# A change to a kernel

A Trainium2 kernel in raw Bass. Each change is traced through the code before it is run; then its result is given, and at the end why.

## The inputs

From the reference program:

~~~python
D_MODEL = 1024
BATCH = 1
SEQ = 256
DEPTH = 2
CHUNK = 64
HEAD_DIM = 64
ATTN_WIDTH = D_MODEL // 2
RWKV_WIDTH = D_MODEL - ATTN_WIDTH
N_Q_HEADS = ATTN_WIDTH // HEAD_DIM
N_KV_HEADS = 2
GQA_GROUP = N_Q_HEADS // N_KV_HEADS
KV_WIDTH = N_KV_HEADS * HEAD_DIM
WINDOW = 128
WINDOW_CHUNKS = WINDOW // CHUNK
N_RWKV_HEADS = RWKV_WIDTH // HEAD_DIM
DECAY_LORA = max(32, int(round(1.8 * D_MODEL ** 0.5 / 32)) * 32)
AAA_LORA = max(32, int(round(1.8 * D_MODEL ** 0.5 / 32)) * 32)
GATE_LORA = max(32, int(round(0.6 * D_MODEL ** 0.8 / 32)) * 32)
RWKV_LNX_EPS = 64e-5
PEER_HEADS = 8
PEER_TOPK = 16
N_SUBKEYS = 128
N_EXPERTS = N_SUBKEYS * N_SUBKEYS
PEER_HALF = 128
PEER_TOKEN_BLOCK = 128
PLE_DIM = 256
NORM_EPS = 1e-6
NEG_INF = -1e30
OFF_Q = 0
OFF_K = OFF_Q + ATTN_WIDTH
OFF_V = OFF_K + KV_WIDTH
OFF_RWKV = OFF_V + KV_WIDTH
RWKV_IN = 3 * RWKV_WIDTH + DECAY_LORA + AAA_LORA + GATE_LORA
IN_WIDTH = OFF_RWKV + RWKV_IN
kernel_name = "hybrid_swa_rwkv7_peer_block"
~~~

The reference program's inputs, by name, type and shape:

~~~text
x: float32 [1, 256, 1024]
p: float32 [2, 1, 256, 256]
norm_mix: float32 [2, 1024]
w_in: float32 [2, 1024, 2592]
b_in: float32 [2, 2592]
attn_sinks: float32 [2, 8]
attn_out_norm: float32 [2, 512]
rwkv_mu: float32 [2, 1824]
rwkv_w0: float32 [2, 512]
rwkv_w_up: float32 [2, 64, 512]
rwkv_a0: float32 [2, 512]
rwkv_a_up: float32 [2, 64, 512]
rwkv_g_up: float32 [2, 160, 512]
rwkv_k_k: float32 [2, 512]
rwkv_k_a: float32 [2, 512]
rwkv_r_k: float32 [2, 8, 64]
rwkv_lnx_w: float32 [2, 512]
rwkv_lnx_b: float32 [2, 512]
w_out: float32 [2, 1024, 1024]
norm_ffn: float32 [2, 1024]
peer_wq: float32 [2, 1024, 2048]
peer_keys: float32 [2, 2, 128, 128]
peer_u: float32 [2, 16384, 1024]
peer_v: float32 [2, 16384, 1024]
norm_ple: float32 [2, 1024]
ple_proj: float32 [2, 256, 1024]
ple_gate: float32 [2, 1024, 1024]
norm_final: float32 [1024]
~~~

## The kernel

This version passes the check below. Parts that the changes do not touch are left out, as marked.

~~~python
from contextlib import ExitStack
import numpy as np
import concourse.bass as bass
from concourse import mybir
F32 = mybir.dt.float32
F32R = mybir.dt.float32r
F16 = mybir.dt.float16
U32 = mybir.dt.uint32
ALU = mybir.AluOpType
ACT = mybir.ActivationFunctionType
AX = mybir.AxisListType
P = 128
DEPTH, SEQ, D = 2, 256, 1024
TB = SEQ // P
KT = D // P
CHUNK, HD, NH, NKV = 64, 64, 8, 2
NCHUNK = SEQ // CHUNK
EPS, LNX_EPS = 1e-6, 64e-5
EXP_MINUS_HALF = float(np.exp(-0.5))
SLOPES = [float(2.0 ** (-8.0 * (h + 1) / NH)) for h in range(NH)]
RW_TILES, IN_TILES = 15, 21
QKV_TILES, T_K, T_V = 6, 4, 5
T_LORA, T_GATE = 12, 13
PH, TOPK, NSUB = 8, 16, 128
HC = 2 * PH
SLOTS = PH * TOPK
STARTS, WIDTHS = (0, 48, 80), (48, 32, 48)
NQ, WIDEST = len(WIDTHS), max(WIDTHS)
HELD = WIDTHS[0] + WIDTHS[1]
JOINT = NSUB - HELD
GROUP = 8
NGROUPS = SEQ // GROUP
REP = 8
GATE_UP = 2.0 ** 15
A_EXP, A_TOP, A_LOOP = 32, 44, 48
RING, SLABW = 4, 2048
S_IN, S_LORA, S_OUT, S_WQ, S_PEER, S_PLE, S_LAST, S_ALL = 0, 11, 12, 16, 24, 152, 156, 160
S_UV, S_VV = S_PEER + HELD // 2, S_PEER + HELD // 2 + JOINT
DEEP = 4
N_PRE, N_ALL = 45, 311
WQ_DVE = 4
N_EARLY = N_PRE - (HC - WQ_DVE)
POOL_WQ = HC - WQ_DVE
POOL_U = A_LOOP
POOL_ALL = POOL_WQ + POOL_U
DVE_U, DVE_V, DVE_ALL = HELD - POOL_U, 2 * NSUB - HELD, N_ALL - POOL_ALL
C_UV, C_VV = HELD, HELD + 2 * JOINT
C_GMIX, C_GFFN, C_GPLE, C_BIN, C_MU = 0, 8, 16, 24, 45
C_W0, C_A0, C_KK, C_KA, C_RK, C_LNW, C_LNB, C_AN, C_SINK, C_KEYS = 60, 64, 68, 72, 76, 80, 84, 88, 92, 100
NVEC = C_KEYS + 2 * NSUB
K_ID, K_ONES, K_PMASK, K_LMASK, K_EYE, K_RESET, K_DIST0, K_DIST1, K_IOTA, K_IOTA16 = 0, 128, 256, 384, 768, 832, 1088, 1216, 1472, 1600
NCONST = 1616
LEVELS = 6
PT_BANKS, AOT_BANKS = (3, 0, 1, 2, 3, 0), (2, 3)
def fills(layer, n):
    per_layer = S_ALL // RING - (1 if n % RING else 0)
    return layer * per_layer + n // RING + 1
def place_of(s):
    return s % HELD
def half(c):
    return slice(64 * c, 64 * c + 64)
def side(h, c):
    return (c + h) % 2
def skewed(h):
    return h // 2 if h % 2 == 0 else (h // 2 + 2) % 4
TOK_BANKS = (0, 4, 6)
PROD_BANKS = (0, 1, 2, 3, 4, 5, 6, 7)
SCAN_ORDER = (0, 1, 2, 3, 5, 4, 7, 6)
B_SA, B_Y, B_RHS, B_ST = 0, 2, 4, 6
def two_groups(g):
    order = []
    for i in range(4):
        order += [(4 * g + i, 0), (4 * g + 4 + i, 1)]
    for i in range(4):
        order += [(4 * g + i, 1), (4 * g + 4 + i, 0)]
    return order
class Tile:
    def __init__(self, layer, slab, half, count, low, by_pool):
        self.layer, self.slab, self.half, self.count, self.low, self.by_pool = layer, slab, half, count, low, by_pool
def projection_tile(layer, stage, k):
    slab, first = {"in": (S_IN, 0), "out": (S_OUT, IN_TILES), "wq": (S_WQ, IN_TILES + KT), "ple": (S_PLE, N_PRE)}[stage]
    peer = stage == "ple"
    by_pool = stage == "wq" and k >= WQ_DVE
    low = layer * POOL_ALL + k - WQ_DVE if by_pool else layer * DVE_ALL + first + k + (DVE_U + DVE_V - POOL_WQ) * peer
    return Tile(layer, slab + k // 2, k % 2, layer * N_ALL + first + k + 2 * NSUB * peer, low, by_pool)
def hybrid_encoder(nc, x, w_slabs, peer_slabs, vecs, consts, p_t, g_final, out):
    with ExitStack() as ctx:
        def sem(name):
            return ctx.enter_context(nc.semaphore(name))
        first = (nc.sbuf_base + 31) // 32 * 8
        def place(name, at, shape, dt=F32):
            return nc.alloc_sbuf_tensor_at(name, [P] + shape, dt, offset=4 * (first + at))
        xres = place("xres", 0, [TB, D])
        hTh = place("hTh", 2048, [KT, SEQ], F32R)
        hTl = place("hTl", 4096, [KT, SEQ], F32R)
        ring = place("ring", 6144, [RING, SLABW])
        cst = place("cst", 14336, [NCONST])
        gate_sum = place("gate_sum", 16016, [WIDTHS[1], GROUP])
        vec = place("vec", 16400, [DEPTH, NVEC])
        pTh = place("pTh", 17120, [DEPTH, 2, SEQ], F32R)
        pTl = place("pTl", 18144, [DEPTH, 2, SEQ], F32R)
        stat = place("stat", 19168, [256])
        M = 19424
        high = place("high", M, [DEEP, D], F32R)
        low = place("low", M + DEEP * D, [DEEP, D], F32R)
        R = M + 8192
        zeros = place("zeros", R + 25088, [P])
        iota_half = place("iota_half", R + 25216, [NSUB], F16)
        praw = place("praw", R + 24064, [DEPTH, 2, SEQ])
        xn = place("xn", R, [TB, D])
        gfin = place("gfin", R + 6144, [D])
# ... lines 112 to 126 left out
        PX = (place("PX0", M + 4096, [TB * NH, CHUNK]), place("PX1", M + 7168, [TB * NH, CHUNK]))
        X = place("X", R + 9216, [TB * NH, CHUNK])
        XS = place("XS", R + 10240, [TB * NH, CHUNK])
        XT = place("XT", R + 21504, [TB * NH, CHUNK])
# ... lines 131 to 150 left out
        ST = place("ST", R + 20480, [2, 4, HD])
# ... lines 152 to 155 left out
        GA = place("GA", R, [HELD, SEQ])
        WH = place("WH", R + 20480, [2, SEQ], F32R)
        WL = place("WL", R + 20992, [2, SEQ], F32R)
# ... lines 159 to 179 left out
        PS = ctx.enter_context(nc.psum_tensor("PS", [P, 8, 512], F32))
# ... lines 181 to 197 left out
        filled = [sem(f"filled{i}") for i in range(RING)]
        part_hi, low_dve, low_pool, part_used = (sem(n) for n in ("part_hi", "low_dve", "low_pool", "part_used"))
        zeros_made = sem("zeros_made")
        sumsq, rms, xn_ready, xT_ps, hT_hi, hT_lo = (sem(n) for n in ("sumsq", "rms", "xn_ready", "xT_ps", "hT_hi", "hT_lo"))
        x_ready, out_ps, gate_ps = (sem(n) for n in ("x_ready", "out_ps", "gate_ps"))
        bq_ready, in_evac, r_mixed, r_scaled, mixed = (sem(n) for n in ("bq_ready", "in_evac", "r_mixed", "r_scaled", "mixed"))
        vtA_ps, vtA_ready, sc_ps, lg_made, nm_ready, p_ready = (sem(n) for n in ("vtA_ps", "vtA_ready", "sc_ps", "lg_made", "nm_ready", "p_ready"))
        pT_ps, pT_ready, pv_ps, ao_ready, ao_ssq, ao_ms, ao_rms, ao_normed, aoT_ps, yTa_hi, yTa_ready = (
            sem(n) for n in ("pT_ps", "pT_ready", "pv_ps", "ao_ready", "ao_ssq", "ao_ms", "ao_rms", "ao_normed", "aoT_ps", "yTa_hi", "yTa_ready"))
        lora_in, lora_ps, gates_ready, g_ready = (sem(n) for n in ("lora_in", "lora_ps", "gates_ready", "g_ready"))
        kk_ready = sem("kk_ready")
        sqk_ready, kss_ps, kss_max, knorm, rn_ps, csum_ready, decay_ready = (
            sem(n) for n in ("sqk_ready", "kss_ps", "kss_max", "knorm", "rn_ps", "csum_ready", "decay_ready"))
        rk_ready, bonus_ps, bonus_ready, bkt_ready, tok_ps, tok_ready = (
            sem(n) for n in ("rk_ready", "bonus_ps", "bonus_ready", "bkt_ready", "tok_ps", "tok_ready"))
        prod_ps, prod_ready, prod_raw, kprod_ready, m_ps, xm_ready, px_ready, xpt_ps, x_ps, x_made, xs_ps, xs_made = (
            sem(n) for n in ("prod_ps", "prod_ready", "prod_raw", "kprod_ready", "m_ps", "xm_ready", "px_ready", "xpt_ps", "x_ps", "x_made", "xs_ps", "xs_made"))
        rhs_ps, rhs_ready, sa_ps, sa_ready, y_ps, y_ready, st_ps, st_ready, wend_ready = (
            sem(n) for n in ("rhs_ps", "rhs_ready", "sa_ps", "sa_ready", "y_ps", "y_ready", "st_ps", "st_ready", "wend_ready"))
        yc_ready, ysq_ready, yv_ready, ystd, yn_ready, yT_ps, yg_ready, yTr_hi, yTr_ready = (
            sem(n) for n in ("yc_ready", "ysq_ready", "yv_ready", "ystd", "yn_ready", "yT_ps", "yg_ready", "yTr_hi", "yTr_ready"))
        q_ready, psc_ps, psc_ready = (sem(n) for n in ("q_ready", "psc_ps", "psc_ready"))
        bd_ready, bexp_ready, slot_ready, slot_ps, slot_T = (sem(n) for n in ("bd_ready", "bexp_ready", "slot_ready", "slot_ps", "slot_T"))
        parts_made, repeated = sem("parts_made"), sem("repeated")
        is_i2_made, hots_made, spread_ps, gates_summed, gated = (sem(n) for n in ("is_i2_made", "hots_made", "spread_ps", "gates_summed", "gated"))
        ga_ready, w_hi, w_lo, peer_ps = (sem(n) for n in ("ga_ready", "w_hi", "w_lo", "peer_ps"))
        sgm_ready, ple_sum = (sem(n) for n in ("sgm_ready", "ple_sum"))
        out_ready, out_done = sem("out_ready"), sem("out_done")
        dve_step, act_step, pool_step = sem("dve_step"), sem("act_step"), sem("pool_step")
        block = ctx.enter_context(nc.Block())
        def raw(slab, part):
            return ring[:, slab % RING, part * D:(part + 1) * D]
        c0 = [N_ALL * L + N_PRE for L in range(DEPTH)]
# ... lines 231 to 234 left out
        def _(sp):
# ... lines 236 to 238 left out
            def load(layer, n, src):
                sp.dma_start(ring[:, n % RING, :], src).then_inc(filled[n % RING], 16)
            def wait_free(L, n):
# ... lines 242 to 246 left out
                elif before < S_LORA:
                    sp.wait_ge(low_dve, projection_tile(Lb, "in", min(2 * before + 1, IN_TILES - 1)).low + 1)
                elif before < S_WQ:
                    sp.wait_ge(low_dve, projection_tile(Lb, "out", 2 * (before - S_OUT) + 1).low + 1)
                elif before < S_PEER:
                    tile = projection_tile(Lb, "wq", 2 * (before - S_WQ) + 1)
                    sp.wait_ge(low_pool if tile.by_pool else low_dve, tile.low + 1)
                elif before >= S_PLE:
                    sp.wait_ge(low_dve, projection_tile(Lb, "ple", 2 * (before - S_PLE) + 1).low + 1)
                else:
                    sp.wait_ge(low_dve, v0[L] + DVE_V - 2 * (S_PLE - 1 - before))
            for L in range(DEPTH):
# ... lines 259 to 279 left out
                with sp.Fori(0, (S_PLE - S_VV) // RING - 1) as i:
                    for j in range(RING):
                        sp.wait_ge(low_dve, v0[L] + 2 * JOINT + 2 * (RING * i + j) + 2)
                        load(L, j, peer_slabs[L, RING * i + (j + S_VV - S_PEER + RING)])
                for n in range(S_PLE, S_LAST + 1):
# ... lines 285 to 298 left out
            def link(ins):
                steps[0] += 1
                ins.then_inc(pool_step, 1)
                pool.wait_ge(pool_step, steps[0])
            def norm(r):
                for tb in range(TB):
                    pool.wait_ge(sumsq, TB * r + tb + 1)
                    link(pool.tensor_scalar(rstd[:, tb:tb + 1], ssq[:, tb:tb + 1], EPS, None, ALU.add))
                    pool.tensor_tensor(rstd[:, tb:tb + 1], rstd[:, tb:tb + 1], minus_half, ALU.pow).then_inc(rms, 1)
# ... lines 308 to 326 left out
                def split_tile(half, place, count, j):
                    pool.wait_ge(part_hi, count + 1)
                    b = (c0[L] + j) % DEEP
                    pool.tensor_tensor(low[:, b], ring[:, place, half * D:(half + 1) * D], high[:, b].bitcast(F32), ALU.subtract).then_inc(low_pool, 1)
# ... lines 331 to 336 left out
        def _(act):
            steps = [0]
            def link(ins):
                steps[0] += 1
                ins.then_inc(act_step, 1)
                act.wait_ge(act_step, steps[0])
            def split(tile):
                if tile.count >= DEEP:
                    act.wait_ge(part_used, tile.count - DEEP + 1)
                act.wait_ge(filled[tile.slab % RING], 16 * fills(tile.layer, tile.slab))
                act.copy(high[:, tile.count % DEEP], raw(tile.slab, tile.half)).then_inc(part_hi, 1)
# ... lines 348 to 361 left out
            for L in range(DEPTH):
                V = vec[:, L]
                def early():
                    if L:
                        for k in range(1, 3):
                            split(projection_tile(L, "in", k))
                    else:
                        split(projection_tile(L, "in", 0))
                        act.wait_ge(in_v, 16)
# ... lines 371 to 376 left out
                def exps(tb):
                    act.wait_ge(nm_ready, TB * L + tb + 1)
                    lg = lg1 if tb else lg0
                    for h in range(NH):
                        c = tb * NH + h
                        act.activation(lg[:, h], lg[:, h], ACT.Exp, bias=anm[:, c:c + 1], accum_out=arow[:, c:c + 1])
                    act.activation(asink[:, tb * NH:(tb + 1) * NH], asink[:, tb * NH:(tb + 1) * NH], ACT.Exp).then_inc(p_ready, 1)
                def evacuate_pT(n):
                    act.wait_ge(pT_ps, 6 * L + n + 1)
                    src = PS[:, PT_BANKS[n]]
                    if n < 2:
                        act.copy(PT0[:, 4 * n:4 * n + 4], src.rearrange("p (a b) -> p a b", a=4)).then_inc(pT_ready, 1)
                    else:
                        act.copy(PT1[:, 2 * (n - 2):2 * (n - 1)], src.rearrange("p (a c b) -> p a c b", a=2, c=2)).then_inc(pT_ready, 1)
# ... lines 391 to 449 left out
                def token_order(n):
                    act.wait_ge(tok_ps, 2 * (3 * L + n + 1))
                    act.copy((vtok, btok, ktok)[n][:], PS[:, TOK_BANKS[n]:TOK_BANKS[n] + 2]).then_inc(tok_ready, 1)
# ... lines 453 to 463 left out
                def second_copies(n0):
                    act.wait_ge(xs_ps, n0 + 2)
                    act.copy(pair(XS, 0), PS[:, 4:6, 0:4 * CHUNK]).then_inc(xs_made, 2)
                for lv in range(LEVELS - 1):
                    n0 = 4 * ((LEVELS - 1) * L + lv)
                    for g in (0, 2):
                        act.wait_ge(x_ps, n0 + g + 2)
                        act.copy(pair(X, g), PS[:, g:g + 2, 0:4 * CHUNK]).then_inc(x_made, 2)
                        if g == 0:
                            second_copies(n0)
# ... lines 474 to 477 left out
                def square(c):
                    act.wait_ge(yc_ready, NCHUNK * L + c + 1)
                    act.activation(quarter(ysq, c), quarter(yc, c), ACT.Square, scale=HD ** -0.5).then_inc(ysq_ready, 1)
                def root(c):
                    act.wait_ge(yv_ready, NCHUNK * L + c + 1)
                    act.activation(gvar[:, 4 * c:4 * c + 4], gvar[:, 4 * c:4 * c + 4], ACT.Sqrt).then_inc(ystd, 1)
# ... lines 484 to 495 left out
                for n in range(2):
                    split(projection_tile(L, "out", 4 + n))
                    act.wait_ge(yg_ready, 2 * L + n + 1)
                    act.copy(hTh[:, 4 + 2 * n:6 + 2 * n], ytmp[:, 2 * n:2 * n + 2]).then_inc(yTr_hi, 1)
                for k in range(6, KT):
                    split(projection_tile(L, "out", k))
                for k in range(2):
                    split(projection_tile(L, "wq", k))
                def rest():
                    for k in range(2, 4):
                        split(projection_tile(L, "wq", k))
                norm(3 * L + 1, V[:, C_GFFN:C_GFFN + KT], rest)
                act.activation(stat[:, 152:153], minus_half, ACT.Gelu)
                def split_tile(count, j, place, half, fill):
                    act.wait_ge(part_used, c0[L] + count - DEEP + 1)
                    act.wait_ge(filled[place], fill)
                    act.copy(high[:, (c0[L] + j) % DEEP], ring[:, place, half * D:(half + 1) * D]).then_inc(part_hi, 1)
                def split_u(i, j):
                    split_tile(8 * i + j, j, j // 2 % RING, j % 2, 16 * fills(L, S_PEER + j // 2) + 16 * i)
                def scores_out(m):
                    act.wait_ge(psc_ps, HC * L + m + 1)
                    act.copy(sc[:, :, m], PS[:, m % 4, 0:SEQ].rearrange("p (a b) -> p a b", a=TB)).then_inc(psc_ready, 1)
                for m in range(HC):
                    tile = projection_tile(L, "wq", m)
                    act.wait_ge(part_used, tile.count + 1)
                    act.copy(qT[:, m], PS[:, 4 + m % 4, 0:SEQ]).then_inc(q_ready, 1)
                    if m + 4 < HC:
# ... lines 523 to 527 left out
                scores_out(HC - 1)
                def gelu(place, j):
                    act.activation(GA[:, bass.ds(place, 1)], PS[:, 6 + j % 2:7 + j % 2, 0:SEQ], ACT.Gelu).then_inc(ga_ready, 1)
                def split_uv(i, j, v):
                    split_tile(2 * RING * i + (C_UV + 2 * j + v), 2 * j + v, j % RING, v, 16 * fills(L, S_UV + j) + 16 * i)
                def split_vv(i, j):
                    split_tile(8 * i + (C_VV + j), j, j // 2 % RING, j % 2, 16 * fills(L, S_VV + j // 2) + 16 * i)
                def split_w(s, place, j, v_before):
                    act.wait_ge(part_used, c0[L] + 1 + v_before)
                    act.copy(WH[:, j % 2:j % 2 + 1], GA[:, bass.ds(place, 1)]).then_inc(w_hi, 1)
                g0 = NGROUPS * NQ * L
                def repeat(g, group, b):
                    if L or not isinstance(g, int) or g > 1:
                        act.wait_ge(hots_made, g0 - 1 + g)
                    tokens = bass.ds(GROUP * group, GROUP)
                    act.copy(repeats[:, b], decoded[:, :, tokens].unsqueeze(3).broadcast_to([P, 4, GROUP, REP])).then_inc(repeated, 1)
# ... lines 544 to 555 left out
                        act.wait_ge(bd_ready, TB * (L + 1))
                        act.activation(slot[:, 2], slot[:, 2], ACT.Exp).then_inc(bexp_ready, 1)
                    if e == A_TOP:
                        act.wait_ge(parts_made, L + 1)
                        repeat(0, 0, 0)
                        repeat(1, 1, 1)
                for e in range(A_LOOP, HELD):
                    if e < HELD - 4:
                        split_u((e + DEEP) // 8, (e + DEEP) % 8)
                    else:
                        split_uv(0, (e - HELD + 4) // 2, (e - HELD + 4) % 2)
                    gelu(e, e)
                    repeat(e - A_LOOP + 2, (e - A_LOOP + 2) % NGROUPS, e % 2)
                act.wait_ge(gated, NGROUPS * (NQ * L + 1))
                split_w(0, 0, 0, 0)
                def step(i, j, s, spreading=True):
                    act.wait_ge(w_lo, NSUB * L + 1 + s)
                    split_uv(i, j + 2, 0)
                    gelu(s, j)
                    split_w(s + 1, s + 1, j + 1, C_UV + 2 * s - 1)
                    split_uv(i, j + 2, 1)
                    if spreading:
                        repeat(s + (NGROUPS + 2), (s + 2) % NGROUPS if isinstance(s, int) else s + 2, j % 2)
                with act.Fori(0, NGROUPS // RING - 1) as i:
                    for j in range(RING):
                        step(i, j, RING * i + j)
                for s in range(NGROUPS - RING, JOINT - 2):
                    step(s // RING, s % RING, s, s < NGROUPS)
                for s in range(JOINT - 2, JOINT):
                    act.wait_ge(w_lo, NSUB * L + 1 + s)
                    act.wait_ge(part_used, c0[L] + C_UV + 2 * s + 1)
                    gelu(s, s)
                    if s + 1 == STARTS[1]:
                        act.wait_ge(gated, NGROUPS * (NQ * L + 2))
                    split_w(s + 1, s + 1, s + 1, C_UV + 2 * s - 1)
                    for n in ((0,), (1, 2))[s - JOINT + 2]:
                        split_vv(0, n)
                def late(n, i, j, place, more=True, again=False):
                    split_w(n, place, j + 1, C_VV - 1 + n)
                    if more:
                        split_vv(i, j + 3)
                    if again:
                        repeat(n + (2 * NGROUPS + 2), n + 2, j % 2)
                with act.Fori(0, NGROUPS // 8 - 1) as i:
                    for j in range(8):
                        late(8 * i + j, i, j, 8 * i + (j + JOINT + 1), again=True)
                for n in range(NGROUPS - 8, NGROUPS):
# ... lines 603 to 613 left out
                for k in range(KT):
                    act.wait_ge(xT_ps, 4 * (3 * L + 2) + k // 2 + 1)
                    act.activation(hTh[:, k], PS[:, k // 2, (k % 2) * SEQ:(k % 2 + 1) * SEQ], ACT.Identity, scale=V[:, C_GPLE + k:C_GPLE + k + 1]).then_inc(hT_hi, 1)
                norm(3 * L + 2, None)
                for k in range(5, 10):
                    split(projection_tile(L, "ple", k))
                act.activation(ahead, minus_half, ACT.Sigmoid)
                for n in range(4):
# ... lines 622 to 625 left out
                    else:
                        act.wait_ge(part_used, projection_tile(L, "ple", KT + 1).count + 1)
                    act.wait_ge(rms, TB * (3 * L + 2) + n // 2 + 1)
                    act.activation(sgm[:, n // 2, (n % 2) * 512:(n % 2 + 1) * 512], PS[:, n], ACT.Sigmoid, scale=rstd[:, n // 2:n // 2 + 1]).then_inc(sgm_ready, 1)
            norm(3 * DEPTH, None)
        @block.vector
        def _(dve):
            steps = [0]
            def link(ins):
                steps[0] += 1
                ins.then_inc(dve_step, 1)
                dve.wait_ge(dve_step, steps[0])
            def split(tile):
                dve.wait_ge(part_hi, tile.count + 1)
                b = tile.count % DEEP
                dve.tensor_tensor(low[:, b], raw(tile.slab, tile.half), high[:, b].bitcast(F32), ALU.subtract).then_inc(low_dve, 1)
            def norm(r, gain, meanwhile=None):
                for tb in range(TB):
                    dve.wait_ge(rms, TB * r + tb + 1)
                    dve.tensor_scalar(xn[:, tb], xres[:, tb], rstd[:, tb:tb + 1], None, ALU.mult).then_inc(xn_ready, 1)
                if meanwhile:
                    meanwhile()
                transposed_lows(r, gain)
            def transposed_lows(r, gain):
                for k in range(KT):
                    dve.wait_ge(hT_hi, KT * r + k // 2 * 2 + 2)
                    dve.scalar_tensor_tensor(hTl[:, k], PS[:, k // 2, (k % 2) * SEQ:(k % 2 + 1) * SEQ], gain[:, k:k + 1],
                                             hTh[:, k].bitcast(F32), ALU.mult, ALU.subtract).then_inc(hT_lo, 1)
            def bc(col, n):
                return col.unsqueeze(2).broadcast_to([P, col.shape[1], n])
            for L in range(DEPTH):
                V = vec[:, L]
                def early():
                    if L:
                        split(projection_tile(L, "in", 1))
                    else:
                        split(projection_tile(L, "in", 0))
                        dve.wait_ge(in_v, 16)
# ... lines 664 to 676 left out
                def logits(tb, h0, h1, banks):
                    nk = P * (tb + 1)
                    dist = cst[:, K_DIST1:K_DIST1 + nk] if tb else cst[:, K_DIST0:K_DIST0 + nk]
                    for h in range(h0, h1):
                        at, per = (h - h0) * nk, 512 // nk
                        src = PS[:, banks[(h - h0) // per], at % 512:at % 512 + nk]
                        ins = dve.scalar_tensor_tensor((lg1 if tb else lg0)[:, h], dist, -SLOPES[h], src, ALU.mult, ALU.add)
                    ins.then_inc(lg_made, 1)
                def maxima(tb):
                    c = slice(tb * NH, (tb + 1) * NH)
                    link(dve.tensor_reduce(amax[:, c], (lg1 if tb else lg0)[:], AX.X, ALU.max))
                    link(dve.tensor_tensor(amax[:, c], amax[:, c], sinks, ALU.max))
                    dve.tensor_scalar(anm[:, c], amax[:, c], -1.0, None, ALU.mult)
                    dve.tensor_tensor(asink[:, c], sinks, amax[:, c], ALU.subtract).then_inc(nm_ready, 1)
# ... lines 691 to 774 left out
                def product(n):
                    dve.wait_ge(prod_ps, 8 * L + n + 1)
                    s, q = 8 * (n // 2 % 2) + n % 2, n // 4
                    dve.tensor_tensor(prods[:, s:s + 7:2, 2 * q:2 * q + 2].rearrange("p s j b -> p s (j b)"),
                                      PS[:, PROD_BANKS[n]].rearrange("p (s b) -> p s b", s=4), pm, ALU.mult).then_inc(prod_ready, 1)
# ... lines 780 to 794 left out
                def second_copies(lv):
                    dve.wait_ge(xs_ps, 4 * ((LEVELS - 1) * L + lv) + 4)
                    dve.tensor_copy(pair(XS, 2), PS[:, 6:8, 0:4 * CHUNK]).then_inc(xs_made, 2)
# ... lines 798 to 891 left out
                def split_tile(count, j, place, half):
                    dve.wait_ge(part_hi, c0[L] + 1 + count)
                    b = (c0[L] + j) % DEEP
                    dve.tensor_tensor(low[:, b], ring[:, place, half * D:(half + 1) * D], high[:, b].bitcast(F32), ALU.subtract).then_inc(low_dve, 1)
                def top16(rows, values, vals, idx):
                    first, second = slice(0, 8), slice(8, 16)
# ... lines 898 to 942 left out
                def one_hots(g, b, chunk):
                    if L or not isinstance(g, int) or g > 1:
                        dve.wait_ge(spread_ps, g0 - 1 + g)
                    dve.wait_ge(repeated, g0 + 1 + g)
                    start, width = STARTS[chunk], WIDTHS[chunk]
                    iotas = iota_half[:].rearrange("p (a c) -> p a c", c=REP)
                    dve.tensor_tensor(is_i2[:, b, :, 0:width].rearrange("p t (a c) -> p t a c", c=REP),
                                      iotas[:, start // REP:(start + width) // REP].unsqueeze(1).broadcast_to([P, GROUP, width // REP, REP]),
                                      repeats[:, b, 1].unsqueeze(2).broadcast_to([P, GROUP, width // REP, REP]), ALU.is_equal).then_inc(is_i2_made, 1)
                    dve.tensor_tensor(hot1[:, b].rearrange("p t (a c) -> p t a c", c=REP),
                                      iotas.unsqueeze(1).broadcast_to([P, GROUP, NSUB // REP, REP]),
                                      repeats[:, b, 0].unsqueeze(2).broadcast_to([P, GROUP, NSUB // REP, REP]), ALU.is_equal)
                    dve.wait_ge(is_i2_made, g0 + 1 + g)
                    dve.tensor_tensor(hot2[:, b, :, :, 0:width].rearrange("p q t (a c) -> p q t a c", c=REP),
                                      is_i2[:, b, :, 0:width].rearrange("p t (a c) -> p t a c", c=REP).unsqueeze(1).broadcast_to([P, 2, GROUP, width // REP, REP]),
                                      repeats[:, b, 2:4].unsqueeze(3).broadcast_to([P, 2, GROUP, width // REP, REP]), ALU.mult).then_inc(hots_made, 1)
                def apply_gates(g, group, b, chunk):
                    start, width = place_of(STARTS[chunk]), WIDTHS[chunk]
                    acts = GA[:, start:start + width, bass.ds(GROUP * group, GROUP)]
                    if chunk == 1:
                        dve.wait_ge(gates_summed, NGROUPS * (L - 1) + 1 + g)
                        dve.scalar_tensor_tensor(acts, acts, 1 / GATE_UP, gate_sum[:], ALU.mult, ALU.mult).then_inc(gated, 1)
                    else:
                        dve.wait_ge(spread_ps, g0 + 1 + g)
                        dve.scalar_tensor_tensor(acts, acts, 1 / GATE_UP, PS[:, 4 + b, 0:GROUP * width].rearrange("p (t i) -> p i t", t=GROUP), ALU.mult, ALU.mult).then_inc(gated, 1)
                def sum_gates(g, b):
                    dve.wait_ge(spread_ps, g0 + 1 + g)
                    dve.tensor_reduce(gate_sum[:], PS[:, 4 + b].rearrange("p (t q i) -> p i t q", t=GROUP, q=2), AX.X, ALU.add).then_inc(gates_summed, 1)
                def split_w(s, place, j):
                    dve.wait_ge(w_hi, NSUB * L + 1 + s)
                    dve.tensor_tensor(WL[:, j % 2:j % 2 + 1], GA[:, bass.ds(place, 1)], WH[:, j % 2:j % 2 + 1].bitcast(F32), ALU.subtract).then_inc(w_lo, 1)
                def split_uv(s, j, v):
                    split_tile(2 * s + (C_UV + v), 2 * j + v, j % RING, v)
                def split_vv(n, j):
                    split_tile(n + C_VV, j, j // 2 % RING, j % 2)
                def split_u(e):
                    split_tile(e, e, e // 2 % RING, e % 2)
                one_hots(0, 0, 0)
                for e in range(POOL_U, POOL_U + 2):
                    split_u(e)
                dve.wait_ge(ga_ready, NSUB * L + STARTS[1])
                def first_chunk(g, b, last=False):
                    one_hots(g + 1, (b + 1) % 2, int(last))
                    apply_gates(g, g, b, 0)
                for e in range(A_LOOP, HELD):
                    if e < HELD - 2:
                        split_u(e + 2)
                    first_chunk(e - A_LOOP, e % 2, e == HELD - 1)
                split_uv(0, 0, 0)
                split_uv(0, 0, 1)
                split_w(0, 0, 0)
                def step(s, j, group, chunk, last=False):
                    one_hots(s + (NGROUPS + 1), (j + 1) % 2, chunk + last)
                    split_uv(s + 1, j + 1, 0)
                    sum_gates(s + NGROUPS, j % 2)
                    split_uv(s + 1, j + 1, 1)
                    apply_gates(s + NGROUPS, group, j % 2, chunk)
                    split_w(s + 1, s + 1, j + 1)
                dve.wait_ge(ga_ready, NSUB * L + STARTS[2])
                with dve.Fori(0, NGROUPS // RING - 1) as i:
                    for j in range(RING):
                        step(RING * i + j, j, RING * i + j, 1)
                for s in range(NGROUPS - RING, NGROUPS):
                    step(s, s % RING, s, 1, s == NGROUPS - 1)
                for s in range(NGROUPS, JOINT - 1):
                    split_uv(s + 1, s % RING + 1, 0)
                    split_uv(s + 1, s % RING + 1, 1)
                    split_w(s + 1, s + 1, s + 1)
                split_vv(0, 0)
                split_w(JOINT, JOINT, JOINT)
                dve.wait_ge(ga_ready, NSUB * (L + 1))
                def last_chunk(n, j, place, last=False):
                    split_vv(n + 1, j + 1)
                    if not last:
                        one_hots(n + (2 * NGROUPS + 1), (j + 1) % 2, 2)
                    apply_gates(n + 2 * NGROUPS, n, j % 2, 2)
                    split_w(n + (JOINT + 1), place, j + 1)
                with dve.Fori(0, NGROUPS // 8 - 1) as i:
                    for j in range(8):
                        last_chunk(8 * i + j, j, 8 * i + (j + JOINT + 1))
                for j in range(8):
                    n = NGROUPS - 8 + j
                    last_chunk(n, j, place_of(n + JOINT + 1), j == 7)
                with dve.Fori(NGROUPS // 8, HELD // 8 - 1) as i:
                    for j in range(8):
# ... lines 1028 to 1060 left out
        def _(pe):
# ... lines 1062 to 1075 left out
            def keep_warm(bank, n):
                for _ in range(n):
                    mm(PS[:, bank].rearrange("p (a b) -> p a b", a=4), nil, nil512, start=True, stop=True)
            def channel_rows(tile, dst, norm=None):
                pe.wait_ge(low_pool if tile.by_pool else low_dve, tile.low + 1)
                b, n = tile.count % DEEP, 0
                for k in range(KT):
                    if norm is not None:
                        pe.wait_ge(hT_lo, KT * norm + k + 1)
                    ks = slice(k * P, (k + 1) * P)
                    for w, h in ((high, hTh), (high, hTl), (low, hTh)):
                        ins = mm(dst, w[:, b, ks], h[:, k], start=n == 0, stop=n == 3 * KT - 1)
                        n += 1
                ins.then_inc(part_used, 1)
            def token_rows(L, stage, k0, hi, lo, ktiles, bank0, norm=None, first=True, last=True):
                for k in range(ktiles):
                    tile = projection_tile(L, stage, k0 + k)
                    pe.wait_ge(low_dve, tile.low + 1)
                    if norm is not None:
                        pe.wait_ge(hT_lo, KT * (norm + 1))
                    b = tile.count % DEEP
                    for tb in range(TB):
                        for c, (h, w) in enumerate(((hi, high), (hi, low), (lo, high))):
                            for s in range(2):
                                ins = mm(PS[:, bank0 + 2 * tb + s], h[:, k, tb * P:(tb + 1) * P], w[:, b, s * 512:(s + 1) * 512],
                                         start=first and k == 0 and c == 0, stop=last and k == ktiles - 1 and c == 2)
                    ins.then_inc(part_used, 1)
            def block_after_block(L, stage, k0, hi, lo, done):
                tiles = [projection_tile(L, stage, k0 + k) for k in range(2)]
                pe.wait_ge(low_dve, tiles[1].low + 1)
                for n in range(4):
                    rows, cols = slice(n // 2 * P, (n // 2 + 1) * P), slice(n % 2 * 512, (n % 2 + 1) * 512)
# ... lines 1108 to 1119 left out
            for L in range(DEPTH):
                V = vec[:, L]
                norm(3 * L)
                def scores(tb, h0, h1, banks):
                    nk = P * (tb + 1)
                    for h in range(h0, h1):
                        r = slice(64 * (h // 4), 64 * (h // 4) + 64)
                        at, per = (h - h0) * nk, 512 // nk
                        ins = mm(PS[:, banks[(h - h0) // per], at % 512:at % 512 + nk], aT[r, h % 4, tb * P:(tb + 1) * P], aT[r, T_K, 0:nk],
                                 start=True, stop=True)
                    ins.then_inc(sc_ps, 1)
# ... lines 1131 to 1204 left out
                def gate_products(t):
                    for n in range(2):
                        at = 512 * (n + 1) + t * P
                        ins = mm(PS[:, 2 + t // 2, (t % 2) * SEQ:(t % 2 + 1) * SEQ], w[:, at:at + P], xg_s[:, n], start=n == 0, stop=n == 1)
                    if t == 3:
                        ins.then_inc(lora_ps, 1)
# ... lines 1211 to 1221 left out
                def token_order(n, src):
                    for c in range(NCHUNK):
                        for h in range(NH):
                            o, r = c // 2 * 256 + h // 2 * HD, half(h % 2)
                            ins = mm(PS[half(side(h, c)), TOK_BANKS[n] + h % 2, o:o + HD], src[r, h // 2, 64 * c:64 * c + 64], ident[r, r], start=True, stop=True)
                            if c == NCHUNK - 1 and h >= NH - 2:
                                ins.then_inc(tok_ps, 1)
# ... lines 1229 to 1238 left out
                def chunk_products(q, u):
                    for i in range(4):
                        for odd, c in ((0, 0), (1, 0), (0, 1), (1, 1)):
                            h, r = 2 * i + odd, half(odd)
                            ins = mm(PS[half(side(h, c)), PROD_BANKS[4 * q + 2 * u + odd], i * P:(i + 1) * P],
                                     (bt, kt)[q][r, i, u * P + 64 * c:u * P + 64 * c + 64], ar[r, i, u, :, half(c)], start=True, stop=True)
                            if i == 3 and c == 1:
                                ins.then_inc(prod_ps, 1)
# ... lines 1247 to 1257 left out
                def columns(s):
                    return slice(CHUNK * (s % 4), CHUNK * (s % 4 + 1))
                def scan(bank, c, left, right, start, stop, done=None):
                    for n, h in enumerate(SCAN_ORDER):
                        o = (skewed(h) % 2) * HD
                        out = half(h % 2) if bank == B_ST else half(side(h, c))
                        ins = mm(PS[out, bank + skewed(h) // 2, o:o + HD], left(h), right(h), start=start and h // 2 % 2 == 0, stop=stop,
                                 skip_group_check=True)
                        if done is not None and n >= 6:
                            ins.then_inc(done, 1)
# ... lines 1268 to 1273 left out
                def values(c):
                    scan(B_RHS, c, product(2, c), token(vtok, c), True, c == 0, None if c else rhs_ps)
                def new_state(c):
                    scan(B_ST, c, token(ktok, c), token(vtok, c), True, False)
                ends_group = lambda g, s, c: (s, c) in ((4 * g + 3, 1), (4 * g + 7, 0))
                x0 = 4 * (LEVELS - 1) * L
                def level_product(i):
                    for g in (0, 2):
                        pe.wait_ge(x_made, 4 * i + (x0 + g + 2))
                        mm(PS[:, g, 0:CHUNK], nil, nil[:, 0:CHUNK], start=True, stop=True)
                        for s, c in two_groups(g):
                            ins = mm(PS[half(1 - c), s // 4, columns(s)], Mone[half(c), s], X[half(c), s], start=True, stop=True)
                            if ends_group(g, s, c):
                                ins.then_inc(m_ps, 1)
                for g in (0, 2):
                    pe.wait_ge(prod_raw, 4 * L + g + 2)
                    pe.wait_ge(xm_ready, 8 * L + g + 2)
                    for s, c in two_groups(g):
                        ins = mm(PS[half(c), s // 4, columns(s)], XT[half(c), s], ident[half(c), half(c)], start=True, stop=True)
                        if ends_group(g, s, c):
                            ins.then_inc(x_ps, 1)
                        ins = mm(PS[half(1 - c), 4 + s // 4, columns(s)], ident[half(c), half(c)], XT[half(c), s], start=True, stop=True)
                        if ends_group(g, s, c):
                            ins.then_inc(xs_ps, 1)
                with pe.Fori(0, LEVELS - 2) as i:
                    level_product(i)
                    for g in (0, 2):
                        pe.wait_ge(px_ready, 4 * i + (x0 + g + 2))
                        mm(PS[:, g, 0:CHUNK], nil, nil[:, 0:CHUNK], start=True, stop=True)
                        for s, c in two_groups(g):
                            o = half(1 - c)
                            ins = mm(PS[half(c), s // 4, columns(s)], XS[o, s], PX[L][o, s], start=True, stop=True)
                            if ends_group(g, s, c):
                                ins.then_inc(x_ps, 1)
                            ins = mm(PS[o, 4 + s // 4, columns(s)], PX[L][o, s], XS[o, s], start=True, stop=True)
                            if ends_group(g, s, c):
                                ins.then_inc(xs_ps, 1)
                level_product(LEVELS - 2)
                pe.wait_ge(prod_ready, 4 * (L + 1))
                pe.wait_ge(kprod_ready, 2 * (L + 1))
                pe.wait_ge(xs_made, x0 + 4 * (LEVELS - 1))
                values(0)
                new_state(0)
                for g in (0, 2):
                    pe.wait_ge(px_ready, x0 + 4 * (LEVELS - 2) + g + 2)
                    for s, c in two_groups(g):
                        ins = mm(PS[half(c), s // 4, columns(s)], PX[L][half(1 - c), s], XS[half(1 - c), s], start=True, stop=True)
                        if ends_group(g, s, c):
                            ins.then_inc(xpt_ps, 1)
                pe.wait_ge(xm_ready, 8 * (L + 1))
                for c in range(NCHUNK):
                    if c:
# ... lines 1326 to 1340 left out
                def transpose_y(tb, done=None):
                    pe.wait_ge(yn_ready, NCHUNK * L + 2 * tb + 2)
                    for h in (0, 2, 4, 6, 1, 3, 5, 7):
                        for c in (2 * tb, 2 * tb + 1):
                            r, t = half(side(h, c)), h // 2
                            o = (c % 2) * 256 + skewed(h) * HD
                            ins = mm(PS[half(h % 2), 4 + c % 2, t * P + tb * CHUNK:t * P + (tb + 1) * CHUNK], yc[r, tb, o:o + HD], ident[r, r], start=True, stop=True)
                            if done is not None and h == 7:
                                ins.then_inc(done, 1)
# ... lines 1350 to 1360 left out
                def key_scores(m):
                    pe.wait_ge(q_ready, HC * L + m + 1)
                    if m >= 4:
                        pe.wait_ge(psc_ready, HC * L + m - 3)
                    keys = V[:, C_KEYS + (m % 2) * NSUB:C_KEYS + (m % 2 + 1) * NSUB]
                    for tb in range(TB):
                        ins = mm(PS[:, m % 4, tb * P:(tb + 1) * P], qT[:, m, tb * P:(tb + 1) * P], keys, start=True, stop=True)
                    ins.then_inc(psc_ps, 1)
# ... lines 1369 to 1374 left out
                key_scores(HC - 1)
                pe.wait_ge(psc_ready, HC * (L + 1))
                for n in range(4):
                    mm(PS[:, n].rearrange("p (a b) -> p a b", a=4), nil, nil512, start=True, stop=False, skip_group_check=True)
                g0 = NGROUPS * NQ * L
                def hidden(e, j, b, second=False, by_dve=False):
                    if second:
                        pe.wait_ge(low_dve, v0[L] + 1 + 2 * (e - HELD))
                    elif by_dve:
                        pe.wait_ge(low_dve, d0[L] + 1 + (e - POOL_U))
                    else:
                        pe.wait_ge(low_pool, u0[L] + 1 + e)
                    if L or not isinstance(e, int) or e > 1:
                        pe.wait_ge(ga_ready, NSUB * L - 1 + e)
                    b, n = (c0[L] + b) % DEEP, 0
                    for k in range(KT):
                        ks = slice(k * P, (k + 1) * P)
                        for u, h in ((high, hTh), (high, hTl), (low, hTh)):
                            ins = mm(PS[:, 6 + j % 2, 0:SEQ], u[:, b, ks], h[:, k], start=n == 0, stop=n == 3 * KT - 1)
                            n += 1
                    ins.then_inc(part_used, 1)
                def spread(g, b, chunk):
                    width = WIDTHS[chunk]
                    pe.wait_ge(hots_made, g0 + 1 + g)
                    if L or not isinstance(g, int) or g > 1:
                        pe.wait_ge(gated, g0 - 1 + g)
                    for t in range(GROUP):
                        if chunk == 1:
                            at = 2 * t * width
                            ins = mm(PS[:, 4 + b, at:at + 2 * width], hot1[:, b, t], hot2[:, b, :, t, 0:width], start=True, stop=True)
                            continue
# ... lines 1406 to 1408 left out
                def spend(e, j, b, low_sem, low_count):
                    pe.wait_ge(low_sem, low_count)
                    pe.wait_ge(w_lo, NSUB * L + 1 + e)
                    b = (c0[L] + b) % DEEP
                    for tb in range(TB):
                        for w, v in ((WH, high), (WH, low), (WL, high)):
                            for s in range(2):
                                ins = mm(PS[:, 2 * tb + s], w[:, j % 2, tb * P:(tb + 1) * P], v[:, b, s * 512:(s + 1) * 512],
                                         start=False, stop=False, skip_group_check=True)
                    ins.then_inc(part_used, 1)
                for e in range(4):
                    hidden(e, e, e)
# ... lines 1421 to 1492 left out
def lay_out(a):
    f = np.float32
    A, RW = 768, 1824
    w_in, b_in = np.asarray(a["w_in"]), np.asarray(a["b_in"])
    q_order = np.concatenate([np.concatenate([np.arange(HD) + HD * t, np.arange(HD) + HD * (t + 4)]) for t in range(4)])
    def in_tiles(m):
        pad = np.zeros(m.shape[:-1] + (RW_TILES * P - RW,), f)
        return np.concatenate([m[..., q_order], m[..., 512:A], m[..., A:A + RW], pad], -1)
    def column_slabs(w):
        n = w.shape[1] // P
        s = w.reshape(KT, P, n, P).transpose(2, 1, 0, 3).reshape(n, P, D)
        if n % 2:
            s = np.concatenate([s, np.zeros((1, P, D), f)])
        return s.reshape(-1, 2, P, D).transpose(0, 2, 1, 3).reshape(-1, P, SLABW)
    def row_slabs(w):
        return w.reshape(-1, 2, P, D).transpose(0, 2, 1, 3).reshape(-1, P, SLABW)
    def cols(v):
        return v.reshape(-1, P).T
    slabs, vecs, peer = [], [], []
    for L in range(DEPTH):
# ... lines 1513 to 1538 left out
def kernel(**inputs):
# ... lines 1540 to 1543 left out
    for name, v in lay_out(inputs).items():
        v = np.ascontiguousarray(v)
        arrays[f"in_{name}"] = v
        args.append(nc.dram_tensor(f"in_{name}", v.shape, mybir.dt.from_np(v.dtype), kind="ExternalInput").ap())
    out = nc.dram_tensor("out", (P, TB, D), F32, kind="ExternalOutput").ap()
# ... lines 1549 to 1552 left out
~~~

## The check

Each version is built for the chip and then run in the instruction-level simulator with its race detector on. The run must end, and the outputs must be finite and agree with the reference within bounds. A version can fail by a data race, a semaphore race, a deadlock, NaN or inf, wrong values, a read of memory that it has not written, or a refusal by the build. The simulator fills memory that was never written with NaN and refuses most reads of bytes that still belong to an earlier tile.

## Change 1, to the kernel above

~~~diff
--- before.py
+++ after.py
@@ -93,6 +93,7 @@
         xres = place("xres", 0, [TB, D])
         hTh = place("hTh", 2048, [KT, SEQ], F32R)
         hTl = place("hTl", 4096, [KT, SEQ], F32R)
+        hT = place("hT", 2048, [2, KT, SEQ], F32R)
         ring = place("ring", 6144, [RING, SLABW])
         cst = place("cst", 14336, [NCONST])
         gate_sum = place("gate_sum", 16016, [WIDTHS[1], GROUP])
@@ -210,8 +211,8 @@
             sem(n) for n in ("sqk_ready", "kss_ps", "kss_max", "knorm", "rn_ps", "csum_ready", "decay_ready"))
         rk_ready, bonus_ps, bonus_ready, bkt_ready, tok_ps, tok_ready = (
             sem(n) for n in ("rk_ready", "bonus_ps", "bonus_ready", "bkt_ready", "tok_ps", "tok_ready"))
-        prod_ps, prod_ready, prod_raw, kprod_ready, m_ps, xm_ready, px_ready, xpt_ps, x_ps, x_made, xs_ps, xs_made = (
-            sem(n) for n in ("prod_ps", "prod_ready", "prod_raw", "kprod_ready", "m_ps", "xm_ready", "px_ready", "xpt_ps", "x_ps", "x_made", "xs_ps", "xs_made"))
+        h_summed, prod_ps, prod_ready, prod_raw, kprod_ready, m_ps, xm_ready, px_ready, xpt_ps, x_ps, x_made, xs_ps, xs_made = (
+            sem(n) for n in ("h_summed", "prod_ps", "prod_ready", "prod_raw", "kprod_ready", "m_ps", "xm_ready", "px_ready", "xpt_ps", "x_ps", "x_made", "xs_ps", "xs_made"))
         rhs_ps, rhs_ready, sa_ps, sa_ready, y_ps, y_ready, st_ps, st_ready, wend_ready = (
             sem(n) for n in ("rhs_ps", "rhs_ready", "sa_ps", "sa_ready", "y_ps", "y_ready", "st_ps", "st_ready", "wend_ready"))
         yc_ready, ysq_ready, yv_ready, ystd, yn_ready, yT_ps, yg_ready, yTr_hi, yTr_ready = (
@@ -568,10 +569,13 @@
                     repeat(e - A_LOOP + 2, (e - A_LOOP + 2) % NGROUPS, e % 2)
                 act.wait_ge(gated, NGROUPS * (NQ * L + 1))
                 split_w(0, 0, 0, 0)
+                def gelu_sum(s):
+                    act.wait_ge(h_summed, JOINT * L + 1 + s)
+                    act.activation(GA[:, bass.ds(s, 1)], GA[:, bass.ds(s, 1)], ACT.Gelu).then_inc(ga_ready, 1)
                 def step(i, j, s, spreading=True):
                     act.wait_ge(w_lo, NSUB * L + 1 + s)
                     split_uv(i, j + 2, 0)
-                    gelu(s, j)
+                    gelu_sum(s)
                     split_w(s + 1, s + 1, j + 1, C_UV + 2 * s - 1)
                     split_uv(i, j + 2, 1)
                     if spreading:
@@ -583,8 +587,7 @@
                     step(s // RING, s % RING, s, s < NGROUPS)
                 for s in range(JOINT - 2, JOINT):
                     act.wait_ge(w_lo, NSUB * L + 1 + s)
-                    act.wait_ge(part_used, c0[L] + C_UV + 2 * s + 1)
-                    gelu(s, s)
+                    gelu_sum(s)
                     if s + 1 == STARTS[1]:
                         act.wait_ge(gated, NGROUPS * (NQ * L + 2))
                     split_w(s + 1, s + 1, s + 1, C_UV + 2 * s - 1)
@@ -991,12 +994,17 @@
                 split_uv(0, 0, 0)
                 split_uv(0, 0, 1)
                 split_w(0, 0, 0)
+                def sum_hidden(s, j):
+                    dve.wait_ge(part_used, c0[L] + (C_UV + 1) + 2 * s)
+                    dve.tensor_reduce(GA[:, bass.ds(s, 1)].rearrange("p a b -> p (a b)"), PS[:, 6 + j % 2].rearrange("p (q i) -> p i q", q=2),
+                                      AX.X, ALU.add).then_inc(h_summed, 1)
                 def step(s, j, group, chunk, last=False):
                     one_hots(s + (NGROUPS + 1), (j + 1) % 2, chunk + last)
                     split_uv(s + 1, j + 1, 0)
                     sum_gates(s + NGROUPS, j % 2)
                     split_uv(s + 1, j + 1, 1)
                     apply_gates(s + NGROUPS, group, j % 2, chunk)
+                    sum_hidden(s, j)
                     split_w(s + 1, s + 1, j + 1)
                 dve.wait_ge(ga_ready, NSUB * L + STARTS[2])
                 with dve.Fori(0, NGROUPS // RING - 1) as i:
@@ -1007,8 +1015,10 @@
                 for s in range(NGROUPS, JOINT - 1):
                     split_uv(s + 1, s % RING + 1, 0)
                     split_uv(s + 1, s % RING + 1, 1)
+                    sum_hidden(s, s)
                     split_w(s + 1, s + 1, s + 1)
                 split_vv(0, 0)
+                sum_hidden(JOINT - 1, JOINT - 1)
                 split_w(JOINT, JOINT, JOINT)
                 dve.wait_ge(ga_ready, NSUB * (L + 1))
                 def last_chunk(n, j, place, last=False):
@@ -1387,6 +1397,17 @@
                     if L or not isinstance(e, int) or e > 1:
                         pe.wait_ge(ga_ready, NSUB * L - 1 + e)
                     b, n = (c0[L] + b) % DEEP, 0
+                    if second:
+                        for k in range(KT):
+                            ks = slice(k * P, (k + 1) * P)
+                            if k:
+                                mm(PS[:, 6 + j % 2, 0:SEQ], low[:, b, ks], hTh[:, k], start=False, stop=False, skip_group_check=True)
+                            ins = mm(PS[:, 6 + j % 2].rearrange("p (a b) -> p a b", a=2), high[:, b, ks], hT[:, :, k],
+                                     start=k == 0, stop=k == KT - 1, skip_group_check=True)
+                            if k == 0:
+                                mm(PS[:, 6 + j % 2, 0:SEQ], low[:, b, ks], hTh[:, k], start=False, stop=False, skip_group_check=True)
+                        ins.then_inc(part_used, 1)
+                        return
                     for k in range(KT):
                         ks = slice(k * P, (k + 1) * P)
                         for u, h in ((high, hTh), (high, hTl), (low, hTh)):
~~~

### Trace

**Step 1. The hunks.**
- H1: a new tensor `hT` at word 2048, shape `[2, KT, SEQ]`, F32R, over the bytes of `hTh` and `hTl`.
- H2: a new semaphore `h_summed`.
- H3: ScalarE gains `gelu_sum(s)`, which waits on `h_summed`, applies Gelu in place on `GA[s]` and increments `ga_ready`. It replaces `gelu(s, j)` in `step`.
- H4: for s = 46, 47 the `part_used` wait is removed and `gelu_sum` replaces `gelu`.
- H5: VectorE gains `sum_hidden(s, j)`, which waits on `part_used`, reduces bank `6 + j % 2` into `GA[s]` and increments `h_summed`. In `step` it sits between `apply_gates` and `split_w(s + 1, ...)`.
- H6: the same call for s = 32..46, and for s = 47 after `split_vv(0, 0)`.
- H7: TensorE `hidden(second=True)` fills all 512 columns of bank 6/7 from `hT[:, :, k]`, plus the `low` product in columns 0..255.

**Step 2. Constants.** HELD = 80, JOINT = 48, NGROUPS = 32, NQ = 3, C_UV = 80, DEEP = 4, c0[0] = 45.

**Step 3. H1, the alias.** `hT` covers words 2048..6143, which is `hTh` (2048 words) then `hTl` (2048 words), and ends where `ring` starts. `hT[:, 0, k]` is `hTh[:, k]` and `hT[:, 1, k]` is `hTl[:, k]`. No space is added. No instruction writes under the name `hT`. The bytes are written by the norm as `hTh` and `hTl`, and TensorE has already read them in `hidden(e)` for e < 80. How the builder treats a second name is not printed, so nothing is concluded from it.

**Step 4. H7, the matmuls.** The moving operand is `[128, 2, 256]` with an outer step of 2048 elements inside the row of `hT`. The output is 512 fp32, one bank. At k = 0 the `high` matmul has `start=True`. The Trainium skill (PSUM — Partial Sum Buffer) states that such a matmul clears the bank's written-bits and sets them on what it writes, here all 512 columns, and that matmuls complete in program order. The `low` matmul follows and adds. For k ≥ 1 it precedes the wide one and also adds. `ins` at k = 7 is the last matmul issued, so `part_used` marks the full sum. Columns 0..255 plus 256..511 give high·hTh + low·hTh + high·hTl, the old three terms.

**Step 5. H5, operands and counts.** `"p (q i) -> p i q"` with q = 2 pairs column i with 256 + i, and the output is 256 fp32 in SBUF. `tensor_reduce` has one PSUM input on VectorE, which is legal. The wait is `c0[L] + 81 + 2s`: 126 at s = 0 and 218 at s = 46. The removed H4 wait, `c0[L] + C_UV + 2 * s + 1`, also gives 218 at s = 46, so the count names `hidden(80 + s)`. `h_summed` rises 48 times a layer, which matches `JOINT * L + 1 + s`.

**Step 6. May `GA[s]` be overwritten when `sum_hidden(s)` runs?** The old content is read by ScalarE `split_w` (copy to `WH`) and by VectorE `split_w(s)`. VectorE's read waits on `w_hi ≥ 128L + 1 + s`, so ScalarE's read is complete before VectorE proceeds. VectorE's own read increments `w_lo`, and `sum_hidden` does not wait on `w_lo` directly. It waits on `hidden(80 + s)`, tile count 80 + 2s. `spend(s)`, which waits on `w_lo ≥ 1 + s`, uses count 81 + 2s and comes later by the `part_used` order. In trips 0..31, `one_hots` waits on `repeated` and `apply_gates` on `gates_summed`, a later VectorE increment. In trips 32..46 only `split_uv` waits intervene. `split_uv(s + 1, 0)` waits for ScalarE's tile 82 + 2s, issued in ScalarE's step s − 1 after `w_lo ≥ s` only. `split_uv(s + 1, 1)` needs tile 83 + 2s, which waits on `part_used ≥ c0 + 80 + 2s`, that is `spend(s − 1)`. So no printed wait covers `split_w(s)` there. This is a write after a read on one strict-FIFO engine with two instructions between. It is a possible finding, ranked in step 10.

**Step 7. Bank reuse.** `hidden(e)` waits on `ga_ready ≥ 128L − 1 + e`, the Gelu of e − 2, which follows `sum_hidden(e − 82)` through `h_summed`. The reader of that bank is therefore finished. At e = 80 and 81 the previous readers are `gelu(78)` and `gelu(79)`, with counts 79 and 80. Both are covered.

**Step 8. Progress, trip s = 0, L = 0.** VectorE order: `one_hots(33)`, `split_uv(1, 0)`, `sum_gates(32)`, `split_uv(1, 1)`, `apply_gates`, `sum_hidden(0)`, `split_w(1)`. ScalarE order: wait `w_lo ≥ 1`, `split_uv(0, 2, 0)`, `gelu_sum(0)`, `split_w(1)`, `split_uv(0, 2, 1)`, `repeat(34)`.
- `one_hots(33)` waits on `repeated ≥ 34`. `repeat(33)` is issued at e = 79, before ScalarE's step 0, so it is met.
- VectorE's tiles 82 and 83 were copied by ScalarE at e = 78, 79.
- ScalarE's tile 84 waits on `part_used ≥ 45 + 84 − 4 + 1 = 126`, which is `hidden(80)`. That wait also guarded the old `gelu`.
- `sum_gates(32)` waits on `spread_ps ≥ 33`, which needs `one_hots(32)`, already done.

Does VectorE need anything before `sum_hidden(0)` that ScalarE issues after `gelu_sum(0)`? Tile 85 and `repeat(34)` are first needed in VectorE's trip 1. `w_hi ≥ 2` is needed by `split_w(1)`, placed after the sum. No direct cycle exists.

**Step 9. A cycle through TensorE?** Its loop order is left out (lines 1421 to 1492). In trip s VectorE needs `spread(s + 32)` and `hidden(80 + s)` before the sum. The passing code already needed `spread(s + 32)` before `split_w(s + 1)`, so it precedes `spend(s + 1)`. By `part_used` order, `hidden(81 + s)` precedes `spend(s + 1)`, and it waits for Gelu s − 1, done a trip earlier. `hidden(82 + s)`, which needs Gelu s, follows `spend(s + 1)`. So `spread(s + 32)` never stands behind Gelu s.

At s = 31 the chain is the same and `repeat(65)` follows. In the tail, `sum_hidden(46)` needs tile 172 only. `split_vv(0, 0)` needs ScalarE's `split_vv(0, 0)`, issued in s = 46 after `gelu_sum(46)`, which is met. `sum_hidden(47)` waits on 220, `hidden(127)`, which needs Gelu 45. `split_w(48)` then meets ScalarE's s = 47. The removed H4 wait is carried by `h_summed`.

The wait `ga_ready ≥ 128L + 80` before the loop is met by `gelu(79)`. The wait `ga_ready ≥ 128(L + 1)` follows `sum_hidden(47)`.

**Step 10. Weighing.** The arithmetic is unchanged, the counts agree, banks 6 and 7 are guarded, and no wait cycle forms. Chunk-1 `apply_gates` touches places 48..79, apart from `GA[0..47]`. Two doubts remain. The first is the overwrite of `GA[s]` behind VectorE's own read in trips 32..46, ordered by the in-order queue alone. The measured same-engine hazard in the Trainium skill (VectorE: DVE Perf Modes) is read-after-write, and this is the reverse case. The second is the alias `hT`. The riskiest new cross-engine access is the PSUM read in `sum_hidden`, closed by `dve.wait_ge(part_used, c0[L] + (C_UV + 1) + 2 * s)` before it and the `ga_ready` wait in `hidden` after it. A pass is forecast, with a data race on `GA` as the leading alternative.

Verdict before the run: it passes the check (chance of passing: 57 in 100).

### Result

The version read memory that it had not written, or went out of bounds.

~~~text
RuntimeError: Attempt to read data for sbuf tensor hT_52 (id: 9) accessed memory that's potentially conflicting with
  - hTh_50 (line 92, 
~~~

## Trying a fix

The message says that a read of sbuf tensor `hT_52` (id 9) touched memory that may conflict with `hTh_50`. The 92 belongs to the `hTh_50` entry, after which the message is cut. `hT` starts at word 2048 and covers 2 * 8 * 256 = 4096 words, exactly `hTh` at 2048 and `hTl` at 4096. The norms write those bytes as `hTh` and `hTl`; `hidden(second=True)` then reads them as `hT[:, :, k]`, a tensor under which nothing was ever written. The added `hT = place(...)` line set it off. A repair has to give writers and readers one tensor. Defining both old names as views of `hT` does so at the placement and keeps the wide matmul; rewriting every use would reach left-out lines. No other printed line of the change adds such an alias.

~~~diff
--- before.py
+++ after.py
@@ -92,7 +92,6 @@
             return nc.alloc_sbuf_tensor_at(name, [P] + shape, dt, offset=4 * (first + at))
         xres = place("xres", 0, [TB, D])
-        hTh = place("hTh", 2048, [KT, SEQ], F32R)
-        hTl = place("hTl", 4096, [KT, SEQ], F32R)
         hT = place("hT", 2048, [2, KT, SEQ], F32R)
+        hTh, hTl = hT[:, 0], hT[:, 1]
         ring = place("ring", 6144, [RING, SLABW])
         cst = place("cst", 14336, [NCONST])
~~~

Every write through `hTh` or `hTl` now belongs to `hT`, so the wide read finds its own tensor's written bytes. Addresses, space and counts stay the same. The views are indexed further as `V = vec[:, L]` already is, but a left-out use might need a tensor. The first fault may also have hidden the overwrite of `GA[s]` by `sum_hidden` in trips 32..46, behind VectorE's own unwaited read. That is the larger risk; a pass remains more likely. Chance of passing: 73 in 100.

The patched version failed with a data race.

~~~text
RaceCondition: Single-core race (core 0)
WRITE(GA_110) without proper synchronization with prior op READ(GA_110) which is DVE instruction #959, but this WRITE is only synchronized with DVE instructions through #958.
Prior Instruction I-5917 : DVE TensorTensor wait:S[w_hi]>=33 out=[dt.float32r@WL_112_set:[[512, 128], [1, 256]]] in=[dt.float32@GA_110_set+8192:[[20480, 128], [1, 256]], dt.float32@WH_111_set:[[512, 128], [1, 256]]] op=AluOpType.subtract  update:S[w_lo]++1
Current Instruction I-5923 : DVE TensorReduce wait:S[part_used]>=190 out=[dt.float32@GA_110_set+8192:[[20480, 128], [1, 256]]] in=[dt.float32@PS_set+3072:[[4096, 128], [1, 256], [256, 2]]] op=AluOpType.add axis=AxisListType.X  update:S[h_summed]++1
~~~

### A second try, on top of the first

The first fault is gone: the run got past the reads of `hT`, and a fault it hid now shows, the `GA` overwrite that steps 6 and 10 left as a doubt. The read is VectorE's `split_w(32)`, waiting on `w_hi` 33; the write is `sum_hidden(32)`, since 8192 / (4 * 256)... places the byte-free element offset at 8192 / 256 = 32, and its wait is 45 + 81 + 64 = 190. The write is synchronized through #958, the read is #959. Between them stand only two `split_uv` calls, whose waits reach `spend(31)`, not `spend(32)`. The `sum_hidden` lines set it off. A repair has to make the write wait for that read, whose completion raises `w_lo` to `NSUB * L + 1 + s`. A wait inside `sum_hidden` mends all three call sites at once.

~~~diff
--- before.py
+++ after.py
@@ -995,4 +995,5 @@
                 split_w(0, 0, 0)
                 def sum_hidden(s, j):
+                    dve.wait_ge(w_lo, NSUB * L + 1 + s)
                     dve.wait_ge(part_used, c0[L] + (C_UV + 1) + 2 * s)
                     dve.tensor_reduce(GA[:, bass.ds(s, 1)].rearrange("p a b -> p (a b)"), PS[:, 6 + j % 2].rearrange("p (q i) -> p i q", q=2),
~~~

`split_w(s)` always precedes `sum_hidden(s)` on VectorE and brings `w_lo` to exactly the awaited count, so the write is ordered behind the read in every trip and no cycle can form. The next increment, by `split_w(s + 1)`, follows the wait on the same engine. ScalarE's read is covered through `w_hi`, and its in-place Gelu through `h_summed`. What remains is an unseen fault later in the run, or in layer 1; a pass is likely. Chance of passing: 88 in 100.

The patched version passed the check.

The run confirms both repairs together. It was not run on a chip. The view definition changes no address; the `w_lo` wait supplies the missing order at s = 32..47 and gives up no part of the change. Trips 0..31 of layer 0 raised no race without it, and layer 1 has the same waits in that loop, so the two later call sites alone could probably carry it; that version was not run. The second cause's "8192 / (4 * 256)..." is false: the offset counts elements, and 8192 / 256 = 32.

## Why change 1 failed

Two rules decide the case. The first is the check's own, and the first message shows it: bytes last written under one allocation still belong to it, so most reads through a separately placed tensor are refused, this one included. Before the change TensorE read these bytes under the names that wrote them.

By the code only the checker objects to the alias: the bytes are the intended ones, and TensorE has already read them as `hTh` and `hTl` for e < 80 (not run on a chip).

The second is the race detector's: issue order on VectorE does not order `sum_hidden`'s write behind `split_w`'s earlier read there; a wait or an explicit drain must cover the read's completion. Before the change `gelu` overwrote `GA[s]`, and `act.wait_ge(w_lo, NSUB * L + 1 + s)` in front of it gave that order. The change moved the first overwrite to VectorE and left that wait on ScalarE.

The trace in hindsight. Step 3 held the first deciding fact, "No instruction writes under the name `hT`", and then dropped it: "How the builder treats a second name is not printed, so nothing is concluded from it." The check states that the simulator refuses most reads of bytes that still belong to an earlier tile. Step 10 still listed the alias as a doubt.

Step 6 found the second fault. Step 10 took the overwrite to be "ordered by the in-order queue alone", which the race detector does not accept, and still forecast a pass because the measured hazard is read-after-write. The first patched run reported it at s = 32, the first trip that step 6 named. The call at s = 47 has the same gap: only `split_vv(0, 0)` and waits short of `spend(47)` stand before it.

The counts of step 5 hold: 126 at s = 0 and 45 + 81 + 92 = 218 at s = 46. So does step 9's 220.

To carry over. When a change allocates a new tensor over bytes that other tensors occupy, find under which name the bytes were last written before each read through the new one. If it is another tensor's name, expect the simulator to refuse the read even though the addresses are right. When a write moves to another engine, check that some wait ahead of it there still covers the completion of the earlier reads, even of a read on that same engine; if none does, move or add one.
